# A change to a kernel

A Trainium2 kernel in raw Bass. Each change is traced through the code before it is run; then its result is given, and at the end why.

## The inputs

From the reference program:

~~~python
D_MODEL = 1024
BATCH = 1
SEQ = 1024
DEPTH = 2
DEC_BATCH = 8
DEC_SEQ = 16
PAST_LEN = 2048
CHUNK = 64
N_MIXERS = 2
N_CONV_LAYERS = (DEPTH + 1) // 2
N_HGRN_LAYERS = DEPTH // 2
CONV_K = 31
HG_HEADS = 8
HG_DK = D_MODEL // HG_HEADS
HG_DV = D_MODEL // HG_HEADS
HG_BLOCK = 16
D_FF = 2816
FFN_K = 3
EPS = 1e-6
kernel_name = 'hybrid_conformer_hgrn2_stream_step'
_drawn_inputs = setup_inputs
def setup_inputs(seed: int = 0) -> dict:
    key = jax.random.key(seed)
    ks = iter(jax.random.split(key, 32))
    def nrm(shape, scale):
        return jax.random.normal(next(ks), shape, jnp.float32) * scale
    D, F = D_MODEL, D_FF
    NC, NH = N_CONV_LAYERS, N_HGRN_LAYERS
    return {
        'x_prompt': nrm((BATCH, SEQ, D), 1.0),
        'x_sample': nrm((DEC_BATCH, DEC_SEQ, D), 1.0),
        'cache_conv': nrm((NC, DEC_BATCH, CONV_K - 1, D), 0.5),
        'state_hgrn': nrm((NH, DEC_BATCH, HG_HEADS, HG_DK, HG_DV), 0.5),
        'cache_ffn': nrm((DEPTH, DEC_BATCH, FFN_K - 1, 2 * F), 1.0),
        'norm_mix_w': 1.0 + nrm((DEPTH, D), 0.02),
        'norm_ffn_w': 1.0 + nrm((DEPTH, D), 0.02),
        'norm_final_w': 1.0 + nrm((D,), 0.02),
        'cv_w_pw1': nrm((NC, D, 2 * D), D ** -0.5),
        'cv_b_pw1': nrm((NC, 2 * D), 0.02),
        'cv_w_dw': nrm((NC, CONV_K, D), CONV_K ** -0.5),
        'cv_b_dw': nrm((NC, D), 0.02),
        'cv_ln_g': 1.0 + nrm((NC, D), 0.02),
        'cv_ln_b': nrm((NC, D), 0.02),
        'cv_w_pw2': nrm((NC, D, D), D ** -0.5),
        'cv_b_pw2': nrm((NC, D), 0.02),
        'hg_w_in': nrm((NH, D, 4 * D), D ** -0.5),
        'hg_lb_logits': nrm((NH, D), 0.5),
        'hg_norm_w': 1.0 + nrm((NH, D), 0.02),
        'hg_w_o': nrm((NH, D, D), D ** -0.5),
        'ff_w_up': nrm((DEPTH, D, 2 * F), D ** -0.5),
        'ff_b_up': nrm((DEPTH, 2 * F), 0.02),
        'ff_w_dw': nrm((DEPTH, FFN_K, 2 * F), FFN_K ** -0.5),
        'ff_b_dw': nrm((DEPTH, 2 * F), 0.02),
        'ff_w_down': nrm((DEPTH, F, D), F ** -0.5),
        'ff_b_down': nrm((DEPTH, D), 0.02),
    }
def setup_inputs(seed=0):
    import zlib
    import numpy as np
    out = dict(_drawn_inputs(seed))
    spreads = {}
    factors = {'norm_final_w': 8.2,
     'cv_ln_g': 2.974,
     'cv_ln_b': 3.327,
     'hg_norm_w': 22.359,
     'cv_b_pw2': 2.715,
     'ff_b_dw': 3.55,
     'ff_b_down': 2.781}
    for name, (base, spread) in spreads.items():
        noise = np.random.default_rng([zlib.crc32(name.encode()), seed]).standard_normal(out[name].shape)
        drawn = base * np.exp(spread * noise) if base else spread * noise
        out[name] = __import__('jax').numpy.asarray(drawn.astype(out[name].dtype))
    for name, factor in factors.items():
        out[name] = (out[name] * factor).astype(out[name].dtype)
    return out
~~~

## The kernel

This version passes the check below. Parts that the changes do not touch are left out, as marked.

~~~python
from contextlib import ExitStack
import concourse.bass as bass
from concourse import mybir
ALU = mybir.AluOpType
ACT = mybir.ActivationFunctionType
F32 = mybir.dt.float32
F32R = mybir.dt.float32r
U8 = mybir.dt.uint8
P = 128
D = 1024
SEQ = 1024
NB, NS = 8, 16
T = SEQ + NB * NS
KD = D // P
# ... lines 15 to 17 left out
BLK = 32
# ... lines 19 to 30 left out
PCH = SEQ // P
# ... lines 32 to 56 left out
PW1 = [("G", 0), ("V", 0)]
for _c in range(1, KD - 1):
    PW1 += [("G", _c)] + ([("C", _c - 1)] if _c - 1 in TOEPLITZ else []) + [("V", _c)]
PW1 += [("G", KD - 1), ("V", KD - 1), ("C", KD - 2), ("C", KD - 1), ("MEAN", 0), ("VAR", 0), ("NONE", 0)]
# ... lines 61 to 77 left out
JOINED = (2, 4, 6)
A_CHUNKS = 5
WIDE = 6 * P // 4
# ... lines 81 to 83 left out
BIGS = [("F", 0), ("Q", 0), ("V", 0)]
for _h in range(HEADS - 1):
    BIGS += ([("G", _h)] if _h < HEADS - 2 else []) + [(_w, _h + 1) for _w in "VFQ"]
BIGS += [("G", HEADS - 2), ("G", HEADS - 1)]
STORED, W_OF_HEAD0, W_STEP = {("F", 0): D_HG, ("Q", 0): D_HG + 1}, D_HG + 8, 5
for _h in range(HEADS):
    STORED["V", _h] = D_HG + (2 if _h == 0 else 5 * _h + 1)
    STORED["G", _h] = STORED["V", _h] + 1
    if _h:
        STORED["F", _h], STORED["Q", _h] = D_HG + 5 * _h - 1, D_HG + 5 * _h
SMALLS = []
for _h in range(HEADS):
# ... lines 96 to 99 left out
    SMALLS += [(_n, _h) for _n in ("KT", "DS", "NS", "O")]
# ... lines 101 to 111 left out
NARROW = ("SUM", "J2B", "J4B", "J6B", "NS")
def small_place(what):
    return 1 if what in NARROW else 0
# ... lines 115 to 133 left out
def build(nc, d_w, d_x, d_par, d_taps, d_ffp, d_fhist, d_chist, d_state, d_const, d_mask,
          o_y, o_convp, o_convs, o_hgp, o_hgs, o_ffn):
    with ExitStack() as ctx:
# ... lines 137 to 173 left out
        GS = over("GS", XH_AT + GS_AT, [P, NB * NS])
        OPS = over("OPS", W_AT, [P, RING, 1024], F32R)
        RAW = [over("RAW0", XH_AT + RAW0_AT, [P, 2, 1024]), over("RAW1", X_AT + 4 * T, [P, 2, 1024])]
        U = over("U", XH_AT + U_AT, [P, 2, 2 + SEQ + NB * (2 + NS)])
        C = over("C", X_AT + KD * T - 2 * (SEQ + NB * (2 + NS)), [P, 2, SEQ + NB * (2 + NS)])
# ... lines 179 to 189 left out
        WH = sb("WH", [P, 2, 1024], F32R)
        WL = sb("WL", [P, 2, 1024], F32R)
        HGA = sb("HGA", [P, ARENA_F])
        at = [0]
        def cut(*shape, of=None):
# ... lines 195 to 204 left out
        GLUS = [cut(PW + NB * SW, of=HGA) for _ in range(3)]
        WT_FLAT = cut(4 * BLK * SW, of=HGA)
        WT = WT_FLAT.rearrange("p (g t i) -> p g t i", g=BLK, t=2)
        TAPS = cut(CONV_K, KD, of=HGA)
        squares_at = at[0]
        XT = [cut(BLK, COLS, of=HGA) for _ in range(2)]
        XT_LAST = [XT_END[:, t * BLK * COLS:(t + 1) * BLK * COLS].rearrange("p (g b) -> p g b", g=BLK) for t in range(2)]
        WT_LAST = WT_END[:].rearrange("p (g t i) -> p g t i", g=BLK, t=2)
        BT = cut(COLS, BLK, of=HGA)
        STMP = cut(NB, BLK, of=HGA)
        at[0] = squares_at
        CSQ = cut(3, T, of=HGA)
        CACC = WT_FLAT[:, 2 * BLK * SW:2 * BLK * SW + T]
        at[0] = 4 * T
        LSQ = cut(NCH * KD, CW, of=HGA)
# ... lines 220 to 223 left out
        EXT = 2 + SEQ + NB * (2 + NS)
# ... lines 225 to 240 left out
        QFS = [cut(T, of=HGA) for _ in range(2)]
        KRS = [cut(T, of=HGA) for _ in range(2)]
        FG = cut(T, of=HGA)
        TOT = cut(T, of=HGA)
        GATE = cut(T, of=HGA)
        VF_FLAT = cut(T, of=HGA)
        VF = VF_FLAT.rearrange("p (c t) -> p c t", c=TCH)
        VT = cut(TCH, P, of=HGA)
        KT = cut(TCH, P, of=HGA)
        SC = cut(TCH, P, of=HGA)
        OSQ = cut(TCH, P, of=HGA)
        SIN = cut(NB, P, of=HGA)
        ST = cut(PCH, P, of=HGA)
        VM = cut(NB, P, of=HGA)
        MASK = cut(LEVELS * P // 4, of=HGA).bitcast(U8).rearrange("p (l c) -> p l c", l=LEVELS)
# ... lines 256 to 354 left out
        def way_op(r):
# ... lines 356 to 358 left out
            else:
                of = WH if (slot - 2) % 4 < 2 else WL
                v = of[:, (slot - 2) // 4, slot % 2 * 512:(slot % 2 + 1) * 512]
# ... lines 362 to 387 left out
        BANKS = ctx.enter_context(nc.psum_tensor("BANKS", [P, 8, 512], F32))
# ... lines 389 to 408 left out
        def chunk(what, c):
            return small(what)[:, c * P:(c + 1) * P]
        def part_chunks(l, part):
            if part == "A":
                return 0, A_CHUNKS
            return A_CHUNKS, TCH if l < JOINED[1] else PCH
        def wide(h, part):
            if part == "A":
                return X[:, KD - 1, 0:A_CHUNKS * WIDE]
            home = X[:, KD - 2, :] if h < HEADS - 1 else QFS[h % 2 ^ 1]
            return home[:, 0:(TCH - A_CHUNKS) * WIDE]
        def joined_out(l, part, i, n=1):
            at = SMALL_AT[small_place(f"J{l}{part}")] + 2 * P * i
            return FLAT[:, at:at + 2 * P * n]
# ... lines 423 to 508 left out
        def third(k):
            return slice(k * CW, (k + 1) * CW)
# ... lines 511 to 540 left out
        def blocks(eng, c, quarters=range(4)):
            for q in quarters:
                own = slice(q * BLK, (q + 1) * BLK)
                for t in range(2):
                    taps = bass.AP(WPD.tensor, (c * P + q * BLK) * WPAD + (1 - t) * BLK,
                                   [[1, BLK], [WPAD, BLK], [1, BLK]])
                    if c < KD - 1:
                        eng.dma_start(WT[own, :, t, own], taps).then_inc(wt_in, 16)
                    else:
                        eng.dma_start(WT_LAST[own, :, t, own], taps).then_inc(last_in, 16)
        block = ctx.enter_context(nc.Block())
        @block.sync
        def _(sp):
# ... lines 554 to 561 left out
            def ffn(layer, u0):
# ... lines 563 to 573 left out
                def op_load(s):
                    out = OPS[:, RING_AT[s % RING], :].bitcast(F32)
                    loaded = next(of for of in op_in if s in of)
# ... lines 577 to 708 left out
            for m in range(KD):
                u, cols = U_WO + m, slice(m * P, (m + 1) * P)
# ... lines 711 to 716 left out
                if m == 2:
                    full_small(sp, "O", HEADS - 1)
# ... lines 719 to 879 left out
                    full(pool, pw1_tile("V", KD - 1))
# ... lines 881 to 937 left out
        def _(pe):
# ... lines 939 to 941 left out
            def product(n, parts, lows=None, hand_over=False, between=None):
                last = len(parts) - 1
                for k, (wh, wl, xh, xl) in enumerate(parts):
# ... lines 945 to 948 left out
                    for q, (w, x) in enumerate(((wh, xh), (wh, xl), (wl, xh))):
                        for c in range(NCH):
                            ins = nc.tensor.matmul(ps_bank(n, c), w, x[:, third(c)],
                                                   start=(k == 0 and q == 0), stop=(k == last and q == 2),
                                                   skip_group_check=between is not None)
# ... lines 954 to 972 left out
            def ffn(layer, t0, u0, m0, q0, last=None):
                def product_part(i, s, pairs):
                    r = PRODUCTS * (layer * UP_ROWS + i) + s
                    w, out = op(r), region(i, s)
                    for p in pairs:
# ... lines 978 to 980 left out
                        for q, (a, b) in enumerate(((0, 0), (0, 1), (1, 0))):
                            for c in range(2):
                                cols = slice(c * SUB, (c + 1) * SUB)
                                ins = nc.tensor.matmul(out[:, cols], w[:, a, p, :], x[:, b, cols],
                                                       start=s in OPENS and p == 0 and q == 0,
                                                       stop=p == PAIRS - 1 and q == 2, skip_group_check=True)
                    if p == PAIRS - 1:
                        ins.then_inc(up_done, 1)
                def ready(i, s):
# ... lines 990 to 992 left out
                    else:
                        loaded = next(of for of in op_in if s in of)
# ... lines 995 to 1044 left out
                def way_couple(q, n):
                    for s in range(PRODUCTS):
                        for ab in range(2):
# ... lines 1048 to 1063 left out
                            for p in range(2):
# ... lines 1065 to 1067 left out
                                for k, (a, b) in enumerate(((0, 0), (0, 1), (1, 0))):
                                    for c in range(2):
                                        cols = slice(c * SUB, (c + 1) * SUB)
                                        ins = nc.tensor.matmul(out[:, cols], w[:, a, p, :], x[:, b, cols],
                                                               start=s in OPENS and p == 0 and k == 0,
                                                               stop=p == 1 and k == 2, skip_group_check=True)
# ... lines 1074 to 1096 left out
            def convolved(c, g0=0, g1=BLK):
# ... lines 1098 to 1106 left out
                for g in range(g0, g1):
# ... lines 1108 to 1111 left out
                    for t in range(2):
                        blocks_of = xt[t][:, g, :].rearrange("p (r b) -> p r b", r=1).broadcast_to([P, times, COLS])
                        ins = nc.tensor.matmul(out, wt[:, g, t, :], blocks_of, start=t == 0, stop=t == 1,
                                               skip_group_check=True)
# ... lines 1116 to 1123 left out
            def mean(k, c):
# ... lines 1125 to 1129 left out
                ins = nc.tensor.matmul(ps_bank(T_MEAN, c), NEG_MEAN, (MSUM if k < EARLY else X[:, k, :])[:, third(c)],
                                       start=k < EARLY, stop=k == KD - 1, skip_group_check=True)
# ... lines 1132 to 1151 left out
            def third_unit():
                n, u = pw1_tile("G", 1), U_PW1 + 2
# ... lines 1154 to 1169 left out
            for c in range(1, KD):
                if c > 1:
                    big(pw1_tile("G", c), U_PW1 + 2 * c)
                big(pw1_tile("V", c), U_PW1 + 2 * c + 1, between=with_conv(c - 1) if c < KD - 1 and c - 1 in TOEPLITZ else None)
# ... lines 1174 to 1189 left out
            def variance(c):
                if c == 0:
                    free_slot(T_VAR)
                for p in range(KD // 2):
                    pe.wait_ge(pair_rdy, KD // 2 * c + p + 1)
                    for t in range(NCH):
                        ins = nc.tensor.matmul(ps_bank(T_VAR, c)[:, t * P:(t + 1) * P],
                                               LSQ[:, KD * c + 2 * p, t * P:(t + 1) * P], ONES,
                                               start=p == 0 and t == 0, stop=p == KD // 2 - 1 and t == NCH - 1,
                                               skip_group_check=True)
# ... lines 1200 to 1205 left out
                    ins = nc.tensor.matmul(MB[:, c % 2, t * P:(t + 1) * P], ONES,
                                           DIAG[:, c * CW + t * P:c * CW + (t + 1) * P], start=True, stop=True)
                ins.then_inc(spread_full, 1)
            variance(0)
            variance(1)
            spread_norm(0)
            variance(2)
            free_slot(T_PW2 + 1)
            idle_products(2, ps_bank(T_PW2 + 1, 2))
            spread_norm(1)
            idle_products(1, ps_bank(T_PW2 + 1, 2))
            spread_norm(2)
            idle_products(3, ps_bank(T_PW2 + 1, 2))
            pe.wait_ge(w_split, U_PW2 + 2)
            free_slot(T_PW2)
            def ln_row(j, c, k):
                s = (U_PW2 + j) % 2
                pe.wait_ge(ln_lo, KD * c + k + 1)
                wh, wl = WH[:, s, k * P:(k + 1) * P], WL[:, s, k * P:(k + 1) * P]
                for q, (w, x) in enumerate(((wh, XH), (wh, XL), (wl, XH))):
                    ins = nc.tensor.matmul(ps_bank(T_PW2 + j, c), w, x[:, k, third(c)],
                                           start=(k == 0 and q == 0), stop=(k == KD - 1 and q == 2),
                                           skip_group_check=True)
                return ins
            for c in range(NCH - 1):
                for k in range(KD):
                    for j in range(2):
                        ln_row(j, c, k)
            for j in range(2):
                for k in range(KD):
                    ins = ln_row(j, NCH - 1, k)
                ins.then_inc(ps_full, 1 if j else T_PW2 + 1 - pw1_tile("C", KD - 1))
            for m in range(2, KD):
                big(T_PW2 + m, U_PW2 + m, hand_over=m == KD - 1)
            ffn(0, T_F0, U_F0, M_F0, Q_F0)
            def part(what, h, k0, k1, lows=None):
                a = big_no(what, h)
                s = (U_HG + a) % 2
                if k0 == 0:
                    pe.wait_ge(w_split, U_HG + a + 1)
                    if (what, h) == ("F", 0):
                        emptied(pe, T_HG - 2)
                    elif (what, h) == ("Q", 0):
                        emptied(pe, T_HG - 1)
                for k in range(k0, k1):
                    if lows is not None:
                        pe.wait_ge(x_lo, lows + k + 1)
                    wh, wl = WH[:, s, k * P:(k + 1) * P], WL[:, s, k * P:(k + 1) * P]
                    for q, (w, x) in enumerate(((wh, XH), (wh, XL), (wl, XH))):
                        for c in range(NCH):
                            if k == 0 and q == 0 and a > 1:
                                if c < NCH - 1:
                                    pe.wait_ge(a_bank, (NCH - 1) * (a - 2) + c + 1)
                                else:
                                    pe.wait_ge(a_free, a)
                            ins = nc.tensor.matmul(big_place(what, h)[:, c, :], w, x[:, k, third(c)],
                                                   start=(k == 0 and q == 0), stop=(k == KD - 1 and q == 2),
                                                   skip_group_check=True)
                if k1 == KD:
                    ins.then_inc(a_full, 1)
            def first_values():
                a = big_no("V", 0)
                s = (U_HG + a) % 2
                pe.wait_ge(w_split, U_HG + a + 1)
                for c in range(NCH):
                    if c < NCH - 1:
                        pe.wait_ge(bank_read, c + 1)
                    else:
                        emptied_big(pe, "F", 0)
                    for k in range(KD):
                        wh, wl = WH[:, s, k * P:(k + 1) * P], WL[:, s, k * P:(k + 1) * P]
                        for q, (w, x) in enumerate(((wh, XH), (wh, XL), (wl, XH))):
                            ins = nc.tensor.matmul(big_place("V", 0)[:, c, :], w, x[:, k, third(c)],
                                                   start=(k == 0 and q == 0), stop=(k == KD - 1 and q == 2))
                ins.then_inc(a_full, 1)
            def take(what, h):
                n = small_rank(what, h)
                if n:
                    pe.wait_ge(s_free[small_place(what)], n)
                elif small_place(what):
# ... lines 1286 to 1291 stand in the diff
                elif h == 0:
                    emptied_big(pe, "V", h)
                pe.wait_ge(kq, h * (LEVELS + 1) + l + 1)
# ... lines 1295 to 1302 stand in the diff
                pe.wait_ge(kq, h * (LEVELS + 1) + 3 + n)
                pe.wait_ge(q_wide, 2 * len(JOINED) * h + n + 1)
                take(f"J{l}{part}", h)
# ... lines 1306 to 1317 stand in the diff
                take("VT", h)
                if h:
                    stream_sums()
                for c in range(TCH):
                    ins = nc.tensor.transpose(chunk("VT", c), VF[:, c, :], IDENT)
                ins.then_inc(s_full, 1)
            def stream_sums():
                nc.tensor.matmul(STREAM_SUMS, ONES, OSQ[:, PCH, :], start=True, stop=True)
            def keys(h):
                pe.wait_ge(kq, (h + 1) * (LEVELS + 1))
                take("KT", h)
                for c in range(TCH):
                    ins = nc.tensor.transpose(chunk("KT", c), KRS[h % 2][:, c * P:(c + 1) * P], IDENT)
                ins.then_inc(s_full, 1)
            def stream_states(h):
                emptied_small(pe, "KT", h)
                pe.wait_ge(vm_rdy, h + 1)
                take("NS", h)
                for b in range(0, NB, 4):
                    rows = slice(b * NS, (b + 4) * NS)
                    ins = nc.tensor.matmul(small("NS")[:, b * P:(b + 4) * P], KT[rows, PCH, :], VM[rows, b:b + 4, :],
                                           start=True, stop=True)
                ins.then_inc(s_full, 1)
            def state_steps(h):
                take("DS", h)
                for c in range(PCH):
                    ins = nc.tensor.matmul(chunk("DS", c), KT[:, c, :], VT[:, c, :], start=True, stop=True)
                ins.then_inc(s_full, 1)
            def outputs(h):
                emptied_small(pe, "DS", h)
                pe.wait_ge(state_in, 16 * (h + 1))
                take("O", h)
                q = QFS[h % 2]
                for c in range(TCH):
                    nc.tensor.matmul(chunk("O", c), VT[:, c, :], SC[:, c, :], start=True, stop=c in (0, PCH))
                    if 0 < c < PCH:
                        nc.tensor.matmul(chunk("O", c), ST[:, c - 1, :], q[:, c * P:(c + 1) * P],
# ... lines 1355 to 1362 stand in the diff
                take("SUM", h)
                if h == HEADS - 1:
                    emptied_small(pe, "O", h)
                    stream_sums()
                squares = OSQ.rearrange("p c t -> p (c t)")
                for a in range(0, SEQ, 512):
                    ins = nc.tensor.matmul(small("SUM")[:, a:a + 512], ONES, squares[:, a:a + 512], start=True, stop=True)
                ins.then_inc(s_full, 1)
            part("F", 0, 0, KD, lows=P_HG)
            part("Q", 0, 0, 5)
            stats(M_HG, Q_HG)
            part("Q", 0, 5, KD)
            first_values()
            scores(0, 0)
            part("G", 0, 0, 4)
            scores(1, 0)
            part("G", 0, 4, KD)
            for h in range(HEADS - 2):
                if h:
                    part("G", h, 0, 2)
                    sums(h - 1)
                    part("G", h, 2, 3)
                    scores(0, h)
# ... lines 1386 to 1399 stand in the diff
                part("F", h + 1, 6, KD)
                joined(6, "B", h)
                part("Q", h + 1, 0, 3)
                keys(h)
                part("Q", h + 1, 3, 5)
                state_steps(h)
                stream_states(h)
                part("Q", h + 1, 5, KD)
                outputs(h)
            h = HEADS - 2
            part("V", h + 1, 0, 2)
            sums(h - 1)
            part("V", h + 1, 2, 3)
            values(h)
            part("V", h + 1, 3, 4)
            scores(0, h)
# ... lines 1416 to 1427 stand in the diff
            part("Q", h + 1, 0, 1)
            joined(6, "B", h)
            part("Q", h + 1, 1, 4)
            keys(h)
            part("Q", h + 1, 4, 5)
            state_steps(h)
            stream_states(h)
            part("Q", h + 1, 5, KD)
            outputs(h)
            h = HEADS - 1
            part("G", h - 1, 0, 2)
            sums(h - 1)
            part("G", h - 1, 2, 3)
            scores(0, h)
# ... lines 1442 to 1455 stand in the diff
            joined(6, "B", h)
            def first_out(k0, k1, highs=True, lows=True):
                u = U_WO
                s = u % 2
                if k0 == 0 and highs:
                    pe.wait_ge(w_split, u + 1)
                    emptied_big(pe, "G", HEADS - 1)
                for k in range(k0, k1):
                    wh, wl = WH[:, s, k * P:(k + 1) * P], WL[:, s, k * P:(k + 1) * P]
                    if highs:
                        pe.wait_ge(x_hi, P_WO + k + 1)
                        for q, w in enumerate((wh, wl)):
                            for c in range(NCH):
                                nc.tensor.matmul(ps_bank(T_HG, c), w, XH[:, k, third(c)], start=(k == 0 and q == 0),
                                                 stop=False, skip_group_check=True)
                    if lows:
                        pe.wait_ge(x_lo, P_WO + k + 1)
                        for c in range(NCH):
                            ins = nc.tensor.matmul(ps_bank(T_HG, c), wh, XL[:, k, third(c)], start=False,
                                                   stop=k == KD - 1, skip_group_check=True)
                if k1 == KD:
                    ins.then_inc(ps_full, 1)
            first_out(0, 3, lows=False)
            keys(h)
            first_out(3, 4, lows=False)
            state_steps(h)
            stream_states(h)
            first_out(4, 6, lows=False)
            outputs(h)
            first_out(0, 1, highs=False)
            sums(h)
            first_out(1, 6, highs=False)
            first_out(6, KD - 1)
            def projected(m, k0, k1):
                u = U_WO + m
                s = u % 2
                if k0 == 0:
                    pe.wait_ge(w_split, u + 1)
                    if m == 1:
                        emptied_small(pe, "SUM", HEADS - 1)
                        emptied_small(pe, "O", HEADS - 1)
                    else:
                        free_slot(T_HG + m)
                for k in range(k0, k1):
                    if m == 1:
                        pe.wait_ge(x_lo, P_WO + (k + 1 if k < KD - 1 else KD + NCH - 1))
                    wh, wl = WH[:, s, k * P:(k + 1) * P], WL[:, s, k * P:(k + 1) * P]
                    for q, (w, x) in enumerate(((wh, XH), (wh, XL), (wl, XH))):
                        for c in range(NCH):
                            ins = nc.tensor.matmul(ps_bank(T_HG + m, c), w, x[:, k, third(c)],
                                                   start=(k == 0 and q == 0), stop=(k == KD - 1 and q == 2),
                                                   skip_group_check=True)
                    if m == KD - 1 and k < KD - 1:
                        ins.then_inc(x_used, 1)
                if k1 == KD:
                    ins.then_inc(ps_full, 1)
            def last_out():
                k, s = KD - 1, U_WO % 2
                wh, wl = WH[:, s, k * P:(k + 1) * P], WL[:, s, k * P:(k + 1) * P]
                for c in range(NCH):
                    pe.wait_ge(x_hi, P_WO + KD + c)
                    for w in (wh, wl):
                        nc.tensor.matmul(ps_bank(T_HG, c), w, XH[:, k, third(c)], start=False, stop=False,
                                         skip_group_check=True)
                    pe.wait_ge(x_lo, P_WO + KD + c)
                    ins = nc.tensor.matmul(ps_bank(T_HG, c), wh, XL[:, k, third(c)], start=False, stop=True,
                                           skip_group_check=True)
                ins.then_inc(ps_full, 1)
            projected(1, 0, KD - 1)
            last_out()
            projected(1, KD - 1, KD)
            for m in range(2, KD):
                projected(m, 0, KD)
            def by_banks(n, parts):
                for c in range(NCH):
                    for k, (wh, wl, xh, xl) in enumerate(parts):
                        for q, (w, x) in enumerate(((wh, xh), (wh, xl), (wl, xh))):
                            ins = nc.tensor.matmul(ps_bank(n, c), w, x[:, third(c)], start=(k == 0 and q == 0),
                                                   stop=(k == len(parts) - 1 and q == 2))
                    ins.then_inc(last_bank, 1)
            ffn(1, T_F1, U_F1, M_F1, Q_F1, TILES - 1)
            def fin_sum(c):
# ... lines 1538 to 1540 left out
                for squares in (ACC, SQ[:, 1, :]):
                    if squares is not ACC:
                        pe.wait_ge(last_sq, c + 1)
                    for t in range(NCH):
                        a = c * CW + t * P
                        ins = nc.tensor.matmul(MB[:, c % 2, t * P:(t + 1) * P], squares[:, a:a + P], ONES,
                                               start=squares is ACC and t == 0,
                                               stop=squares is not ACC and t == NCH - 1, skip_group_check=True)
# ... lines 1549 to 1571 left out
        def _(act):
# ... lines 1573 to 1608 left out
            def sigmoid(c):
                emptied(act, pw1_tile("G", c))
                A(X[:, c, :], X[:, c, :], ACT.Sigmoid, bias=PAR[:, C_BG, c:c + 1]).then_inc(glu_sig, 1)
            def history_out(c):
                act.wait_ge(glu_done, c + 1)
                act.dma_start(o_convs[c], streams(c)[:, :, NS:NS + HIST]).then_inc(cache_out[c % 3], 16)
# ... lines 1615 to 1638 left out
            def new_streams(c):
                act.wait_ge(stmp_rdy, TOEPLITZ.index(c) + 1)
                A(X[:, c, SEQ:T].rearrange("p (b s) -> p b s", b=NB), STMP[:, :, 0:NS], ACT.Copy).then_inc(str_rdy, 1)
# ... lines 1642 to 1668 left out
            full(act, pw1_tile("V", KD - 1))
# ... lines 1670 to 1713 left out
            def ffn(layer, t0, m0, q0, gain, late):
# ... lines 1715 to 1823 left out
                def tap(i, half):
# ... lines 1825 to 1837 left out
                    ac.inc(A(UOUT[:, at, 2:].rearrange("p (b s) -> p b s", b=NB),
                             U[:, half, 2 + SEQ:].rearrange("p (b s) -> p b s", b=NB)[:, :, NS:NS + 2],
# ... lines 1840 to 1968 left out
            def load_state(h):
                act.dma_start(SIN, d_state[h]).then_inc(state_in, 16)
            def flat(v):
                return v.rearrange("p c t -> p (c t)")
            def sigmoid_f(h):
                emptied_big(act, "F", h)
# ... lines 1975 to 1981 left out
            def stream_root():
                return A(OSQ[:, PCH, :], STREAM_SUMS, ACT.Sqrt, bias=EPSC, scale=1.0 / P)
# ... lines 1984 to 1989 left out
            def gate_of(h):
                emptied_big(act, "G", h)
                A(GATE, GATE, ACT.Silu).then_inc(gate_silu, 1)
            def states_out(h):
                emptied_small(act, "DS", h)
                act.dma_start(o_hgp[h], ST[:, PCH - 1, :]).then_inc(state_out, 16)
                emptied_small(act, "NS", h)
                act.dma_start(o_hgs[h], VM).then_inc(state_out, 16)
            def output_of(h):
                full_small(act, "O", h)
                act.wait_ge(norm_rdy, h)
                A(flat(OSQ), small("O"), ACT.Square).then_inc(osq_rdy, 1)
                if h == 0:
                    act.wait_ge(kept, 16 * KD)
                A(X[:, h, :], small("O"), ACT.Copy).then_inc(s_free[small_place("O")], 1)
# ... lines 2005 to 2007 left out
            def widened(l, h):
                n = len(JOINED) * h + JOINED.index(l)
# ... lines 2010 to 2012 left out
                elif h == HEADS - 1:
                    emptied_small(act, "O", h - 1)
                m = 1 << (l - 1)
                for part in "AB":
                    c0, c1 = part_chunks(l, part)
                    q = QFS[h % 2][:, c0 * P:c1 * P].rearrange("p (g w) -> p g w", w=4 * m)[:, :, m:]
                    w = wide(h, part)[:, 0:(c1 - c0) * WIDE].rearrange("p (g w) -> p g w", w=6 * m)[:, :, 0:3 * m]
# ... lines 2020 to 2022 left out
            for h in range(HEADS):
# ... lines 2024 to 2038 left out
                else:
                    full_big(act, "G", h)
# ... lines 2041 to 2094 left out
        def _(dve):
# ... lines 2096 to 2101 left out
            for b in range(3):
                V.memset(GLUS[b][:, 0:HIST], 0.0)
                V.memset(GLUS[b][:, SEQ + HIST:PW], 0.0)
                dc.inc(V.memset(GLUS[b][:, PW:].rearrange("p (b s) -> p b s", b=NB)[:, :, HIST + NS:SW], 0.0))
# ... lines 2106 to 2149 left out
            def gate_in(c):
                n = pw1_tile("G", c)
                full(dve, n)
                scaled(n, X[:, c, :])
            def glu_of(c):
                xc, x_str, glu, g_str = glu_parts(c)
                g_new, s_new, n = glu[:, HIST:HIST + SEQ], g_str[:, :, HIST:HIST + NS], pw1_tile("V", c)
# ... lines 2157 to 2169 left out
            def taps(c, k0, k1):
# ... lines 2171 to 2174 left out
                for k in range(k0, k1):
                    w = TAPS[:, k, c:c + 1]
                    last = k == CONV_K - 1
                    for dst, sums, src in ((xc[:, 0:SEQ] if last else SUMS, SUMS, glu[:, k:k + SEQ]),
                                           (x_str, x_str, g_str[:, :, k:k + NS])):
# ... lines 2180 to 2576 left out
            def projected(what, h, dst):
                full_big(dve, what, h)
                if what == "G":
# ... lines 2580 to 2586 left out
            def key(h):
                mine()
                V.tensor_scalar(KRS[h % 2], FG, -1.0, 1.0, ALU.mult, ALU.add).then_inc(kq, 1)
# ... lines 2590 to 2596 left out
            def pick(l, h):
                what = f"L{l}"
                n = TCH if l < STREAM_LEVELS else PCH
# ... lines 2600 to 2606 left out
            def own(h):
                full_small(dve, "L0", h)
                emptied_big(dve, "Q", h)
                V.tensor_tensor(QFS[h % 2], QFS[h % 2], FG, ALU.mult).then_inc(kq, 1)
                pick(0, h)
            def raised(l, h):
                w, m = (T if l < STREAM_LEVELS else SEQ), 1 << (l - 1)
                kr = KRS[h % 2][:, 0:w].rearrange("p (b h m) -> p b h m", h=2, m=m)
                qf = QFS[h % 2][:, 0:w].rearrange("p (b h m) -> p b h m", h=2, m=m)
# ... lines 2616 to 2622 left out
            def widened(l, h):
                m = 1 << (l - 1)
                a, w = tot[l - 1]
                dve.wait_ge(q_rdy, len(JOINED) * h + JOINED.index(l) + 1)
                if l == JOINED[0]:
                    if h == 0:
                        dve.wait_ge(kept, 16 * KD)
                    elif h == HEADS - 1:
                        emptied_small(dve, "O", h - 1)
                def of(part):
                    c0, c1 = part_chunks(l, part)
                    q = QFS[h % 2][:, c0 * P:c1 * P].rearrange("p (g f m) -> p g f m", f=4, m=m)
                    x = wide(h, part)[:, 0:(c1 - c0) * WIDE].rearrange("p (g f m) -> p g f m", f=6, m=m)
                    g = P // (4 * m)
                    d = TOT[:, a + 4 * g * c0:a + 4 * g * c1].rearrange("p (g f) -> p g f", f=4)
                    return q, x, d, g * (c1 - c0)
                for part in "AB":
                    q, x, d, n = of(part)
# ... lines 2641 to 2643 left out
                for i, part in enumerate("AB"):
                    q, x, d, n = of(part)
# ... lines 2646 to 2653 left out
            def joined_raised(l, h):
                full_small(dve, f"J{l}B", h)
                dc.inc(raised(l, h))
                if l < JOINED[-1]:
# ... lines 2658 to 2661 left out
            def picks(l, part, h):
                full_small(dve, f"J{l}{part}", h)
                m = 1 << (l - 1)
                c0, c1 = part_chunks(l, part)
                n = c1 - c0
                data = joined_out(l, part, 0, n).rearrange("p (c w) -> p c w", w=2 * P)[:, :, 0:WIDE].rearrange(
                    "p c (g f m) -> p c g f m", f=6, m=m)
                to = SC[:, c0:c1, :].rearrange("p c (g f m) -> p c g f m", f=4, m=m)
# ... lines 2670 to 2682 left out
                if (l, part) == (JOINED[1], "B"):
                    dc.inc(V.copy_predicated(SC[:, PCH, :], MASK[:, l, :], joined_out(l, part, n)[:, 0:P]))
# ... lines 2685 to 2695 left out
            def gated(h):
                emptied_small(dve, "O", h)
# ... lines 2698 to 2705 left out
            def stream_values(h):
# ... lines 2707 to 2709 left out
                V.tensor_tensor(VM, VT[:, PCH:PCH + 1, :].broadcast_to([P, NB, P]),
                                ROWM.rearrange("p (b a) -> p b a", a=1).broadcast_to([P, NB, P]), ALU.mult
                                ).then_inc(vm_rdy, 1)
            def states(h):
                full_small(dve, "DS", h)
                a, w = tot[LEVELS - 1]
                for c in range(PCH):
                    if c == 0:
                        ins = V.tensor_copy(ST[:, 0, :], chunk("DS", 0))
                    else:
                        mine()
                        ins = V.scalar_tensor_tensor(out=ST[:, c, :], in0=ST[:, c - 1, :],
                                                     scalar=TOT[:, a + c:a + c + 1], in1=chunk("DS", c),
                                                     op0=ALU.mult, op1=ALU.add)
                    if c < PCH - 1:
                        dc.inc(ins)
                ins.then_inc(s_free[small_place("DS")], 1)
            def stream_states(h):
                full_small(dve, "NS", h)
# ... lines 2729 to 2731 left out
                dc.inc(V.tensor_tensor(VM, SIN, decay.broadcast_to([P, NB, P]), ALU.mult))
                mine()
                vm = VM.rearrange("p b v -> p (b v)")
                V.tensor_tensor(vm, vm, small("NS"), ALU.add).then_inc(s_free[small_place("NS")], 1)
# ... lines 2736 to 2741 left out
            for c in range(NCH):
# ... lines 2743 to 2745 left out
                if c == 0:
                    full_big(dve, "F", 0)
                V.tensor_tensor(FG[:, third(c)], big_place("F", 0)[:, c, :], RSTD[:, third(c)], ALU.mult
                                ).then_inc(a_free if c == NCH - 1 else bank_read, 1)
            projected("Q", 0, QFS[0])
# ... lines 2751 to 2755 left out
            for h in range(HEADS):
# ... lines 2757 to 2762 left out
                own(h)
# ... lines 2764 to 2766 left out
                if h < HEADS - 2:
                    projected("G", h, GATE)
                elif h == HEADS - 2:
                    projected("V", h + 1, VF_FLAT)
                else:
                    projected("G", h - 1, GATE)
# ... lines 2773 to 2788 left out
                projected("F", h + 1, FG)
# ... lines 2790 to 2800 left out
                projected("Q", h + 1, QFS[(h + 1) % 2])
# ... lines 2802 to 2807 left out
            projected("G", h, GATE)
# ... lines 2809 to 2876 left out
def kernel(x_prompt, x_sample, cache_conv, state_hgrn, cache_ffn,
# ... lines 2878 to 2911 left out
    of = [dict(zip("QFVG", (w_in[k * HEADS + h] for k in range(4))),
               W=w_o[:, :, h, :].transpose(1, 0, 2).reshape(P, 1024)) for h in range(HEADS)]
    stream += [of[0]["F"], of[0]["Q"]]
    for h in range(HEADS):
        stream += [of[h]["V"], of[h]["G"]] + ([of[h - 1]["W"]] if h else [])
        stream += [of[h + 1]["F"], of[h + 1]["Q"]] if h + 1 < HEADS else []
    stream.append(of[HEADS - 1]["W"])
    stream += ffn_units(1)
    assert len(stream) == UNITS
    x = np.concatenate([arr(x_prompt)[0], arr(x_sample).reshape(NB * NS, D)])
# ... lines 2922 to 2934 left out
    const = np.concatenate([(s == t), np.ones((P, P), bool), (s // NS == np.arange(NB)[None, :])], 1)
# ... lines 2936 to 2942 left out
    ins = {"w": np.stack(stream), "x": x, "par": par, "taps": taps, "ffp": ffp, "fhist": fhist, "chist": chist,
           "state": state, "const": const.astype(np.float32), "mask": mask.astype(np.float32)}
# ... lines 2945 to 2961 left out
    return (y[:SEQ][None], y[SEQ:].reshape(NB, NS, D), convp, hgp, f[:, None, 0:2], convs, hgs,
            f[:, 2:].reshape(2, NB, 2, 2 * FF))
~~~

## The check

Each version is built for the chip and then run in the instruction-level simulator with its race detector on. The run must end, and the outputs must be finite and agree with the reference within bounds. A version can fail by a data race, a semaphore race, a deadlock, NaN or inf, wrong values, a read of memory that it has not written, or a refusal by the build. The simulator fills memory that was never written with NaN and refuses most reads of bytes that still belong to an earlier tile.

## Change 1, to the kernel above

~~~diff
--- before.py
+++ after.py
@@ -1286,6 +1286,12 @@
                     pe.wait_ge(mb_free, M_HG + 3)
                 else:
                     emptied_big(pe, "Q", 0)
+            HALVES = (slice(0, P // 2), slice(P // 2, P))
+            def near_scores(out, h, c):
+                k, q = KRS[h % 2][:, c * P:(c + 1) * P], QFS[h % 2][:, c * P:(c + 1) * P]
+                for own in HALVES:
+                    ins = nc.tensor.matmul(out[own, own], k[:, own], q[:, own], start=True, stop=True)
+                return ins
             def scores(l, h):
                 if l == 0:
                     emptied_big(pe, "Q", h)
@@ -1295,8 +1301,7 @@
                 what = f"L{l}"
                 take(what, h)
                 for c in range(TCH):
-                    a = slice(c * P, (c + 1) * P)
-                    ins = nc.tensor.matmul(chunk(what, c), KRS[h % 2][:, a], QFS[h % 2][:, a], start=True, stop=True)
+                    ins = near_scores(chunk(what, c), h, c)
                 ins.then_inc(s_full, 1)
             def joined(l, part, h):
                 n = 2 * JOINED.index(l) + (part == "B")
@@ -1306,12 +1311,14 @@
                 c0, c1 = part_chunks(l, part)
                 for c in range(c0, c1):
                     q = wide(h, part)[:, (c - c0) * WIDE:(c - c0 + 1) * WIDE]
-                    ins = nc.tensor.matmul(joined_out(l, part, c - c0)[:, 0:WIDE], KRS[h % 2][:, c * P:(c + 1) * P], q,
-                                           start=True, stop=True)
+                    out, k = joined_out(l, part, c - c0)[:, 0:WIDE], KRS[h % 2][:, c * P:(c + 1) * P]
+                    if l == JOINED[-1]:
+                        ins = nc.tensor.matmul(out, k, q, start=True, stop=True)
+                    else:
+                        for own, of in zip(HALVES, (slice(0, WIDE // 2), slice(WIDE // 2, WIDE))):
+                            ins = nc.tensor.matmul(out[own, of], k[:, own], q[:, of], start=True, stop=True)
                 if (l, part) == (JOINED[1], "B"):
-                    a = slice(PCH * P, T)
-                    ins = nc.tensor.matmul(joined_out(l, part, PCH - c0)[:, 0:P], KRS[h % 2][:, a], QFS[h % 2][:, a],
-                                           start=True, stop=True)
+                    ins = near_scores(joined_out(l, part, PCH - c0)[:, 0:P], h, PCH)
                 ins.then_inc(s_full, 1)
             def values(h):
                 emptied_big(pe, "V", h)
@@ -1355,8 +1362,9 @@
                                          start=False, stop=True)
                 for b in range(NB):
                     a = PCH * P + b * NS
-                    ins = nc.tensor.matmul(chunk("O", PCH)[:, b * NS:(b + 1) * NS], SIN[:, b, :],
-                                           q[:, a:a + NS], start=False, stop=True, skip_group_check=True)
+                    for own in HALVES:
+                        ins = nc.tensor.matmul(chunk("O", PCH)[own, b * NS:(b + 1) * NS], SIN[:, b, own],
+                                               q[:, a:a + NS], start=False, stop=True, skip_group_check=True)
                 ins.then_inc(s_full, 1)
             def sums(h):
                 pe.wait_ge(osq_rdy, h + 1)
@@ -1386,14 +1394,14 @@
                     part("G", h, 3, 5)
                     scores(1, h)
                     part("G", h, 5, KD)
+                part("V", h + 1, 0, 1)
                 joined(2, "A", h)
-                part("V", h + 1, 0, 1)
                 joined(2, "B", h)
                 part("V", h + 1, 1, 3)
                 values(h)
                 part("V", h + 1, 3, 6)
+                part("V", h + 1, 6, KD)
                 joined(4, "A", h)
-                part("V", h + 1, 6, KD)
                 joined(4, "B", h)
                 part("F", h + 1, 0, 6)
                 joined(6, "A", h)
@@ -1416,12 +1424,12 @@
             part("V", h + 1, 4, 6)
             scores(1, h)
             part("V", h + 1, 6, KD)
+            part("F", h + 1, 0, 1)
             joined(2, "A", h)
-            part("F", h + 1, 0, 1)
             joined(2, "B", h)
             part("F", h + 1, 1, 4)
+            part("F", h + 1, 4, 5)
             joined(4, "A", h)
-            part("F", h + 1, 4, 5)
             joined(4, "B", h)
             part("F", h + 1, 5, KD)
             joined(6, "A", h)
@@ -1442,14 +1450,14 @@
             part("G", h - 1, 3, 5)
             scores(1, h)
             part("G", h - 1, 5, KD)
+            part("G", h, 0, 1)
             joined(2, "A", h)
-            part("G", h, 0, 1)
             joined(2, "B", h)
             part("G", h, 1, 2)
             values(h)
             part("G", h, 2, 4)
+            part("G", h, 4, 5)
             joined(4, "A", h)
-            part("G", h, 4, 5)
             joined(4, "B", h)
             part("G", h, 5, KD)
             joined(6, "A", h)
~~~

### Trace

1. The diff, in order.
   - Hunk 1 adds `HALVES` and `near_scores`. Each 128x128 chunk becomes two 64x64 products at partitions 0 and 64, on its diagonal.
   - Hunk 2: `scores` (L0, L1) uses it, over `TCH` = 9 chunks.
   - Hunk 3: `joined` for l = 2 and 4 becomes two products of 64 rows by 96 columns; l = 6 stays whole. The stream chunk of J4B uses `near_scores`.
   - Hunk 4: the per-stream term of O is split over output rows, by `SIN[:, b, own]`.
   - Hunks 5 to 7 move four `part(...)` calls ahead of `joined(2, "A")` or `joined(4, "A")`, and two more likewise in the last head. No semaphore is added or removed.

2. Are the new shapes right? `out[own, own]` is 64x64. The stationary `k[:, own]` is 128x64 and gives 64 output rows; the moving `q[:, own]` is 128x64. In `joined`, `WIDE = 6*P//4` = 192, so the halves are 0:96 and 96:192. Stationary 128x64 and moving 128x96 give 64x96. For O, the stationary is 128x64, the moving 128x16 and the output 64x16. All agree. The contraction stays on 128 partitions. The outputs start at PSUM partition 0 or 64, which are column-tile positions in the Trainium skill page on TensorE. Both operands keep their dtype and memory, and all starts are element aligned.

3. Does an output cross a bank? Chunks of 128 fp32 start at multiples of 128, and joined chunks step by 256 and use 192 columns. The halves are subsets of these, so each remains in the bank its whole chunk used.

4. Are needed scores lost for L0 and L1? `own` treats level 0 and `raised` uses `m = 1 << (l - 1)` with pairs `h=2`. Level l therefore pairs positions inside blocks of 2m. Level 0 is the diagonal and level 1 has blocks of 2. Neither crosses position 64, so the two omitted quarters hold no selected entry.

5. Are needed scores lost for the joined levels? The joined layout has groups of 4m positions widened to 6m columns (`w=4 * m`, `w=6 * m`). For l = 2, m = 2: 8 positions become 12 columns, and 96/12 = 8 groups = 64 positions. For l = 4, m = 8: 32 positions become 48 columns, and 96/48 = 2 groups = 64 positions. So columns 0:96 correspond to positions 0:64 exactly. Joining levels l and l+1 stays within 4m = 32 positions at most. For l = 6, m = 32 and 4m = 128, which crosses the halves; `if l == JOINED[-1]` keeps that product whole.

6. The stream chunk of J4B: streams are `NS` = 16 positions, so pairs within one stream never cross 64. Its 128 columns are read by `V.copy_predicated(SC[:, PCH, :], MASK[:, l, :], joined_out(l, part, n)[:, 0:P])`. The mask selects level 4 entries, in blocks of 16, all in the written quarters.

7. What do readers find in the unwritten quarters? The printed `copy_predicated` reads the whole 128 columns and transfers only selected entries, so stale values are not copied. The rest of `pick` is at left-out lines 2600 to 2606; its form is not shown. If it multiplied by a mask, finite leftovers would still give zero, while NaN would not. The `picks` body is also partly left out, though it takes `data` of full `WIDE` width.

8. Could those quarters never have been written in PSUM? `take("L0", 0)` is the first small use. The preceding big products write `third(c)`, 384 columns wide, so columns 384:512 of a bank depend on other users. `convolved` and both FFN layouts write PSUM before that, and the widths `SUB`, `COLS` and the `region` map are left out. The question stays open on the printed lines: it could show as NaN or as a refused read if some columns were untouched. Later heads read finite leftovers from O, DS, VT or KT, which write complete chunks.

9. Do the stale reads race? The leftovers were written by TensorE earlier, and the Trainium skill's TensorE page says matmuls complete in program order. The increment `ins.then_inc(s_full, 1)` sits on the last matmul, so `full_small` orders the vector read behind every earlier write too. The next writer passes `take` and its `s_free`. Both column halves belong to the same engine and the same row range, so the row-tile collision of the PSUM page does not arise.

10. Accumulation bits: in `near_scores` each product is start and stop, and nothing later adds to it; a cleared bit in the same bank matters to nobody. For O, chunk PCH = 8 is opened by `start=True, stop=c in (0, PCH)` over all 128 partitions, setting bits for its 128 columns in all four quadrants. The loop over b then adds with `start=False`. For b = 0: rows 0:64 and 64:128 of columns 0:16, each once. For b = 7: columns 112:128, each half once. No second `start` intervenes, so each element gets exactly one state term. Row v of the output takes column v of `SIN[:, b, :]`, which `SIN[:, b, own]` preserves.

11. Does moving V ahead of `joined(2, "A")` deadlock? V of head 1 is entry 4 of `BIGS`, so it waits `a_free` at 4 and `a_bank` up to 2*2+2 = 6, meaning G of head 0 is read. The vector stream has `own(h)`, then `projected("G", h, GATE)`, and the joined work from line 2773 on. G is fed by `part("G", ...)` and scores already issued, none depending on J2A. It closes.

12. Head 6: `part("F", 7, 0, 1)` waits for V of head 7, and the vector line `projected("V", h + 1, VF_FLAT)` stands in the same slot. Head 7: `part("G", 7, 0, 1)` waits for G of head 6, read by `projected("G", h - 1, GATE)` in that slot. Neither needs a joined result. The moved `part("V", h + 1, 6, KD)`, `part("F", h + 1, 4, 5)` and `part("G", h, 4, 5)` have k0 above 0, so they contain no wait in `part`. V's `a_full` merely comes before J4A; its count is unchanged, and the small order A, B is unchanged.

13. Weighing: the level arithmetic, masks, bits, order and slots close. The riskiest new access is the first whole-width read of quarters that these products no longer write. Predicated selection as in the printed `copy_predicated` closes its values; previous PSUM contents in left-out layouts are the residual doubt. The forecast is a pass, with a NaN or unwritten read as the chief alternative.

Verdict before the run: it passes the check (chance of passing: 73 in 100).

### Result

The version read memory that it had not written, or went out of bounds.

~~~text
RuntimeError: Attempt to read data for psum tensor BANKS (id: 1) accessed memory that's partially uninitialized
~~~

## Trying a fix

Step 8 foresaw this: the message's tensor `BANKS` likely lacks off-diagonal quarters when head 0 reads L0, L1, J2 or J4 whole. It gives no columns. The quarters need one earlier write; whole head-0 products supply it without touching left-out readers.

~~~diff
--- before.py
+++ after.py
@@ -1290,5 +1290,5 @@
             def near_scores(out, h, c):
                 k, q = KRS[h % 2][:, c * P:(c + 1) * P], QFS[h % 2][:, c * P:(c + 1) * P]
-                for own in HALVES:
+                for own in HALVES if h else (slice(0, P),):
                     ins = nc.tensor.matmul(out[own, own], k[:, own], q[:, own], start=True, stop=True)
                 return ins
@@ -1313,5 +1313,5 @@
                     q = wide(h, part)[:, (c - c0) * WIDE:(c - c0 + 1) * WIDE]
                     out, k = joined_out(l, part, c - c0)[:, 0:WIDE], KRS[h % 2][:, c * P:(c + 1) * P]
-                    if l == JOINED[-1]:
+                    if h == 0 or l == JOINED[-1]:
                         ins = nc.tensor.matmul(out, k, q, start=True, stop=True)
                     else:
~~~

`chunk` and `joined_out` take no head, so head 0 writes every column that later heads read under the same name; those heads keep the halves and find finite leftovers. No wait or count changes, and head 0's products regain their original form. The remaining risk is the left-out body of `pick`, should it use an unselected leftover, or a second fault in the moved calls or the split O term. A pass is likely. Chance of passing: 85 in 100.

The patched version passed the check.

The pass confirms that whole products in head 0 are enough; it does not show which of the four named reads failed first, since the readers and the earlier PSUM layouts are partly left out, and the patched version was not run on a chip. The fault is cured; the split is given up for one head in eight. J4 need not be whole: J2 covers its columns. "head 0's products regain their original form" is too broad: O stays split.

## Why change 1 failed

By the check's text, a version can fail by a read of memory that it has not written; a predicated copy reads its discarded bytes too. Before the change, one matmul wrote each score output whole ahead of its reader; change 1 leaves out the off-diagonal quarters, and in head 0 some of the bytes read there had no earlier writer. In the patched version later heads still read leftovers; the printed `copy_predicated` discards them for the stream chunk of J4B, and the other copies in `pick` and `picks` are left out. A chip would likely be unharmed by change 1 (not run) if those are predicated too: the Trainium skill's PSUM page says PSUM keeps old data or reads 0.0.

The trace in hindsight. Step 8 reached the place and left the question open. Step 13 then let "Predicated selection as in the printed `copy_predicated`" outweigh it. A predicate settles which values are kept, not which bytes are read, and the check objects to the read.

The printed code gave strong warning. The trace never compared the extents of L0 and J2A, 9 * 128 = 1152 against 4 * 256 + 192 = 1216, nor noticed that J2B is the first small product in place 1. So L0 alone, written whole, would not itself write every byte that the joined reads take; the rest depends on earlier PSUM writers, which are partly left out.

Step 8 also listed O, DS, VT and KT as the leftovers for later heads. `NARROW` puts J2B and J4B in place 1, where NS and SUM write complete chunks and J6B, left whole, writes its own columns. Step 9 takes as given that "The leftovers were written by TensorE earlier", which step 8 had left open for head 0. In the patched version the whole products of head 0 cover both places. The arithmetic of steps 2, 5, 10 and 11 recounts correctly.

To carry over. When a matmul is cut to the blocks that a mask selects, compare the written rectangle with the full extent of each read of that PSUM place until every byte read there has been written under the same name, with finite values and by no other tile since; a predicated copy still reads the discarded bytes, which the simulator refuses if they were never written.
